# A change to a kernel

A Trainium2 kernel in Tile for eight cores. Each change is traced through the code before it is run; then its result is given, and at the end why.

## The inputs

From the reference program:

~~~python
D_MODEL = 2048
BATCH = 1
SEQ = 512
DEPTH = 1
GRID_W = 64
HEAD_DIM = 128
MIX_WIDTH = D_MODEL
NA_WIDTH = MIX_WIDTH // 2
DA_WIDTH = MIX_WIDTH - NA_WIDTH
NA_HEADS = NA_WIDTH // HEAD_DIM
DA_HEADS = DA_WIDTH // HEAD_DIM
DA_QK_DIM = HEAD_DIM // 2
NA_WIN_ROWS_MAX = 8
NA_WIN_COLS = 16
T5_BUCKETS = 32
T5_MAX_DIST = 128
D_FF = -(-8 * D_MODEL // (3 * 256)) * 256
Q_BLOCK = 128
EPS = 1e-6
PROJ_WIDTH = 3 * NA_WIDTH + 2 * DA_HEADS * 2 * DA_QK_DIM + DA_WIDTH
kernel_name = "hybrid_na_diffattn_adaln_block"
_drawn_inputs = setup_float32
def setup_float32(seed: int = 0) -> dict:
    key = jax.random.key(0)
    ks = jax.random.split(key, 20)
    f32 = jnp.float32
    D = D_MODEL
    nrm = lambda k, shape, s: jax.random.normal(k, shape, f32) * s
    return {
        "x": nrm(ks[0], (BATCH, SEQ, D), 1.0),
        "c": nrm(ks[1], (BATCH, D), 1.0),
        "w_ada": nrm(ks[2], (DEPTH, D, 6 * D), 0.5 * D ** -0.5),
        "b_ada": nrm(ks[3], (DEPTH, 6 * D), 0.01),
        "norm1_g": 1.0 + nrm(ks[4], (DEPTH, D), 0.02),
        "w_in": nrm(ks[5], (DEPTH, D, PROJ_WIDTH), D ** -0.5),
        "na_rpb": nrm(ks[6], (DEPTH, NA_HEADS, 2 * NA_WIN_ROWS_MAX - 1, 2 * NA_WIN_COLS - 1), 0.5),
        "na_out_g": 1.0 + nrm(ks[7], (DEPTH, NA_WIDTH), 0.02),
        "da_lambda": nrm(ks[8], (DEPTH, 4, DA_QK_DIM), 0.1),
        "da_subln_g": 1.0 + nrm(ks[9], (DEPTH, HEAD_DIM), 0.02),
        "t5_table": nrm(ks[10], (T5_BUCKETS, DA_HEADS), 0.5),
        "w_out": nrm(ks[11], (DEPTH, MIX_WIDTH, D), MIX_WIDTH ** -0.5),
        "norm2_g": 1.0 + nrm(ks[12], (DEPTH, D), 0.02),
        "w_gate": nrm(ks[13], (DEPTH, D, D_FF), D ** -0.5),
        "w_up": nrm(ks[14], (DEPTH, D, D_FF), D ** -0.5),
        "w_down": nrm(ks[15], (DEPTH, D_FF, D), D_FF ** -0.5),
        "final_g": 1.0 + nrm(ks[16], (D,), 0.02),
    }
def setup_float32(seed=0):
    import zlib
    import numpy as np
    out = dict(_drawn_inputs(seed))
    spreads = {}
    factors = {'b_ada': 3.978,
     'norm1_g': 8.0,
     'na_out_g': 8.0,
     'da_lambda': 5.745,
     'da_subln_g': 8.0,
     't5_table': 2.825,
     'norm2_g': 8.0,
     'final_g': 2.906}
    for name, (base, spread) in spreads.items():
        noise = np.random.default_rng([zlib.crc32(name.encode()), seed]).standard_normal(out[name].shape)
        drawn = base * np.exp(spread * noise) if base else spread * noise
        out[name] = __import__('jax').numpy.asarray(drawn.astype(out[name].dtype))
    for name, factor in factors.items():
        out[name] = (out[name] * factor).astype(out[name].dtype)
    return out
def setup_inputs():
    return {k: jnp.asarray(v).astype(jnp.bfloat16) for k, v in setup_float32(0).items()}
~~~

## The kernel

This version passes the check below. Parts that the changes do not touch are left out, as marked.

~~~python
import concourse.bass as bass
from concourse import mybir
BF = mybir.dt.bfloat16
HF = mybir.dt.float16
F32 = mybir.dt.float32
AF = mybir.ActivationFunctionType
OP = mybir.AluOpType
AX = mybir.AxisListType
EPS = 1e-6
NEG = -1.0e30
ALL = ("core_a", "core_b", "hbm")
T5_STARTS = [(-511, 15), (-90, 14), (-63, 13), (-45, 12), (-31, 11), (-22, 10), (-15, 9), (-11, 8),
             (-7, 7), (-6, 6), (-5, 5), (-4, 4), (-3, 3), (-2, 2), (-1, 1), (0, 0), (1, 17), (2, 18),
             (3, 19), (4, 20), (5, 21), (6, 22), (7, 23), (8, 24), (12, 25), (16, 26), (23, 27),
             (32, 28), (46, 29), (64, 30), (91, 31), (512, -1)]
def input_shard_spec():
    return {
        "na_rpb": (None, ALL, None, None),
        "na_out_g": (None, ALL),
        "t5_table": (None, ALL),
        "w_out": (None, None, ALL),
        "norm2_g": (None, ALL),
        "w_gate": (None, None, ALL),
        "w_up": (None, None, ALL),
        "w_down": (None, None, ALL),
        "final_g": (ALL,),
    }
def kernel(tc, ins, outs):
    nc = tc.nc
    V, S, G, T, Y = nc.vector, nc.scalar, nc.gpsimd, nc.tensor, nc.sync
    cores = [list(range(8))]
    pid = Y.partition_id()
    out = outs[0][0]
    def dep(a, b, sync=True):
        if not sync:
            return
        tc.add_manual_dep(a.ins, b.ins.name, mybir.DependencyInfo(
            mybir.DependencyClass.Sync if sync else mybir.DependencyClass.NoSync,
            mybir.DependencyReason.DATA), reason="order")
    queue = []
    def load(dst, src, depth=4, after=None):
        i = Y.dma_start(out=dst, in_=src)
        if len(queue) >= depth:
            dep(i, queue[-depth])
        if after is not None:
            dep(i, after)
        queue.append(i)
        return i
    PEo = tc.manual_schedule()
    with (tc.sbuf_pool(name="sb", bufs=1) as sb,
          tc.psum_pool(name="ps", bufs=1) as ps,
          tc.tile_pool(name="dr", bufs=1, space=bass.MemoryType.DRAM) as dr,
          PEo):
        NB = {"pj": 3, "sc": 2, "tr": 2, "mi": 1}
        def bank(shape, dt, name, tag="mi"):
            return ps.tile(shape, dt, name=name, tag=tag, bufs=NB[tag])
        MA = sb.tile([128, 8, 2], F32, name="MA")
        MB = sb.tile([128, 8, 2], F32, name="MB")
        M2 = sb.tile([128, 8, 4], F32, name="M2")
        ODA = sb.tile([128, 8, 512], BF, name="ODA", tag="r6", bufs=2)
        ONA = sb.tile([128, 8, 512], BF, name="ONA", tag="r6", bufs=2)
        SNA = sb.tile([128, 512], BF, name="SNA")
        X2R = sb.tile([128, 2, 8, 2, 256], BF, name="X2R", tag="r7", bufs=1)
        S2R = sb.tile([128, 2, 256], BF, name="S2R")
        arena = sb.tile([128, 12736], BF, name="arena", tag="r5", bufs=1)
        apos = [0]
        def at(n, dt=HF):
            o = apos[0]
            apos[0] += n
            assert apos[0] <= 12736
            return arena[:, o:o + n].bitcast(dt)
        with tc.collective(replica_groups=cores, sems=14, stream="one",
                           shared_outs=[MA[:], MB[:], M2[:], ODA[:], ONA[:], SNA[:], X2R[:], S2R[:]]) as c1:
            S.preload_act_table_set("natural_log_exp_and_others")
            epsc = sb.tile([128, 1], F32, name="epsc")
            V.memset(epsc[:], EPS)
            def rsqrt(dst, src, scale=1.0, bias=None, tmp=None):
                tmp = dst if tmp is None else tmp
                S.activation(tmp, src, AF.Ln, scale=scale, bias=epsc[:] if bias is None else bias)
                S.activation(dst, tmp, AF.Exp, scale=-0.5)
            def gather(cc, k, dst, src, pat="R p f -> S p R f"):
                inc = cc.remote_dma_broadcast_einops(dst, src, remote_sem=cc.sems[k], repeat=pat)
                cc.wait_inc(cc.sems[k], inc, acquire=[dst])
            cg = sb.tile([32, 128], BF, name="cg")
            S.dma_start(out=cg[0:16, :], in_=ins["c"][0].rearrange("(k p) -> k p", p=128))
            S.dma_start(out=cg[16:32, :], in_=ins["norm1_g"][0].rearrange("(k p) -> k p", p=128))
            trow = sb.tile([1, 32], BF, name="trow")
            S.dma_start(out=trow[:], in_=ins["t5_table"][:, :].rearrange("a b -> b a"))
            grow = sb.tile([4, 128], BF, name="grow")
            rp = sb.tile([15, 31], BF, name="rp")
            S.dma_start(out=rp[:], in_=ins["na_rpb"][0, 0])
            wav = ins["w_ada"][0].rearrange("(k p) f -> p k f", p=128)
            poff = pid * 256 + (pid // 4) * 1024
            brow = sb.tile([2, 256], BF, name="brow")
            brow2 = sb.tile([4, 256], BF, name="brow2")
            ad1 = [sb.tile([128, 16, 256], BF, name=f"ad1{s}", tag="r4", bufs=2) for s in range(2)]
            winv = ins["w_in"][0].rearrange("(k p) f -> p k f", p=128)
            SEG = [3072, 4096, 5120, 0, 1024, 2048]
            wi = sb.tile([128, 16, 6, 128], BF, name="wi", tag="r1", bufs=1)
            def load_wi(k0, k1, segs, after=None):
                for s in segs:
                    load(wi[:, k0:k1, s, :], winv[:, k0:k1, bass.ds(pid * 128 + SEG[s], 128)],
                         after=after if s == segs[0] else None)
            def load_ad1(s, h, after=None):
                load(ad1[s][:, 8 * h:8 * h + 8], wav[:, 8 * h:8 * h + 8, bass.ds(poff + 1024 * s, 256)], after=after)
            mps = {}
            xa = sb.tile([128, 4, 2048], BF, name="xa", tag="r2", bufs=2)
            xn = sb.tile([128, 4, 2048], HF, name="xn", tag="r2", bufs=2)
            xv = ins["x"][0].rearrange("(t p) f -> p t f", p=128)
            for t in range(3):
                load(xa[:, t], xv[:, t])
            for s in range(2):
                Y.dma_start(out=brow[s:s + 1, :], in_=ins["b_ada"][:, bass.ds(poff + 1024 * s, 256)])
            load(xa[:, 3], xv[:, 3])
            load_ad1(0, 0)
            load_ad1(0, 1)
            load_wi(0, 4, range(3))
            load_wi(4, 6, range(3))
            lamt = sb.tile([128, 4, 64], BF, name="lamt")
            Y.dma_start(out=lamt[:].rearrange("p a b -> p (a b)"),
                        in_=ins["da_lambda"][:, :, :].rearrange("o a b -> o (a b)").to_broadcast([128, 256]))
            Y.dma_start(out=grow[0:2], in_=ins["norm2_g"][0].rearrange("(k p) -> k p", p=128))
            Y.dma_start(out=grow[2:3], in_=ins["na_out_g"][:, :])
            Y.dma_start(out=grow[3:4], in_=ins["da_subln_g"][:, :])
            Y.dma_start(out=brow2[:], in_=ins["b_ada"][0].rearrange("(s q) -> s q", s=6)[2:6, bass.ds(pid * 256, 256)])
            onesb = sb.tile([128, 128], BF, name="onesb")
            V.memset(onesb[:], 1.0)
            ident = sb.tile([128, 128], BF, name="ident")
            G.affine_select(out=ident[:], in_=onesb[:], pattern=[[-1, 128]], compare_op=OP.is_equal, fill=0.0,
                            base=0, channel_multiplier=1)
            id16 = sb.tile([128, 128], HF, name="id16")
# ... lines 132 to 134 left out
            flip = sb.tile([128, 128], BF, name="flip")
            G.affine_select(out=flip[:], in_=onesb[:], pattern=[[1, 128]], compare_op=OP.is_equal, fill=0.0,
                            base=-127, channel_multiplier=1)
            onef = sb.tile([128, 1], F32, name="onef")
            V.memset(onef[:], 1.0)
            rows_ = {}
            def rowsum(k, dst, sq_, n, nm, perm=None):
                pr = bank([128, n], F32, "pr" + nm, "tr")
                for j in range(len(sq_)):
                    T.matmul(pr[:], lhsT=onesb[:], rhs=sq_[j], start=(j == 0), stop=(j == len(sq_) - 1))
                row = sb.tile([1, n], BF, name="row" + nm, tag="row", bufs=1)
                if perm is None:
                    rows_[nm] = V.tensor_copy(out=row[:], in_=pr[0:1])
                else:
                    o_, i_ = row[:].rearrange("p (r h c) -> p r h c", r=8, h=8), pr[0:1].rearrange("p (h r c) -> p r h c", r=8, h=8)
                    V.tensor_copy(out=o_[:, 0:4], in_=i_[:, 0:4])
                    S.copy(out=o_[:, 4:8], in_=i_[:, 4:8])
                gather(c1, k, dst, row[:], "R p f -> S (R p) f")
            def spread(nm, rows, n):
                pb_ = bank([128, n], F32, "pb" + nm, "tr")
                T.matmul(pb_[:], lhsT=onesb[:], rhs=rows, start=True, stop=True)
                return pb_
            def gemv(dst, w, c0, k0=0, k1=16):
                for k in range(k0, k1):
                    T.matmul(dst, lhsT=w[:, k, c0:c0 + 128], rhs=cs[:, k:k + 1], start=(k == 0), stop=(k == 15))
            Fd = dr.tile([1, 1024], BF, name="Fd")
            Pd = dr.tile([15, 48], BF, name="Pd")
            EB = dr.tile([16, 15, 32], BF, name="EB")
            EA = dr.tile([2, 8, 15, 16], BF, name="EA")
            W5 = at(896, BF)
            tB = at(256, BF).rearrange("p (a b) -> p a b", a=8)
            tA = at(128, BF).rearrange("p (a b) -> p a b", a=8)
            BX = at(384, BF)
            BB, BA = BX[:, 0:256], BX[:, 256:384]
            pda, rda, eb, ea, fda = Pd[:], ins["na_rpb"][0, 0], EB[:], EA[:], Fd[:]
            def tables(n):
                if n == 0:
                    G.dma_start(out=Fd[:], in_=Fr[:])
                    G.dma_start(out=Pd[:], in_=PB[:])
                    for h in range(2):
                        G.dma_start(out=EA[h], in_=bass.AP(rda.tensor, rda.offset + 8 - 8 * h, [[1, 8], [31, 15], [1, 16]]))
                elif n == 1:
                    G.dma_start(out=W5, in_=bass.AP(fda.tensor, fda.offset, [[1, 128], [1, 896]]))
                    G.dma_start(out=EB[:], in_=bass.AP(pda.tensor, pda.offset, [[1, 16], [48, 15], [1, 32]]))
                    for h in range(2):
                        G.dma_start(out=tA[64 * h:64 * h + 64].rearrange("p a b -> p (a b)"),
                                    in_=bass.AP(ea.tensor, ea.offset + (1 - h) * 8 * 240, [[16, 8], [240, 8], [1, 128]]))
                else:
                    for h in range(2):
                        G.dma_start(out=tB[64 * h:64 * h + 64].rearrange("p a b -> p (a b)"),
                                    in_=bass.AP(eb.tensor, eb.offset + h * 8 * 480, [[32, 8], [480, 8], [1, 256]]))
            a1 = sb.tile([128, 16], F32, name="a1")
            def mod1(s):
                M = (MA, MB)[s]
                pm = bank([128, 2], F32, f"pm{s}")
                for h in range(2):
                    gemv(pm[:, h:h + 1], ad1[s], 128 * h)
                mp = sb.tile([128, 2], F32, name=f"mp{s}")
                mps[s] = V.tensor_tensor(out=mp[:], in0=pm[:], in1=bc1[:, :, s], op=OP.add)
                gather(c1, s, M[:], mp[:])
            def modulate(s):
                M = (MA, MB)[s]
                if s == 1:
                    mod_gain(s)
                for k in range(8):
                    kt = 8 * s + k
                    sh = M[:, k // 2, (k % 2):(k % 2) + 1]
                    if k % 4 == 3:
                        S.activation(xT[:, kt], xT[:, kt], AF.Identity, scale=a1[:, kt:kt + 1], bias=sh)
                    else:
                        V.tensor_scalar(out=xT[:, kt], in0=xT[:, kt], scalar1=a1[:, kt:kt + 1], scalar2=sh,
                                        op0=OP.mult, op1=OP.add)
            def mod_gain(s):
                M = (MA, MB)[s]
                V.scalar_tensor_tensor(out=a1[:, 8 * s:8 * s + 8], in0=M[:, 4:8, :].rearrange("p a b -> p (a b)"), scalar=1.0,
                                       in1=gn1[:, 8 * s:8 * s + 8], op0=OP.add, op1=OP.mult)
            xT = sb.tile([128, 16, 512], HF, name="xT", tag="r3", bufs=1)
            ms = sb.tile([128, 4, 2], F32, name="ms")
            rx = sb.tile([128, 4], F32, name="rx")
            CA = 1152
            def x_stat(t):
                S.activation(xn[:, t, 0:CA], xa[:, t, 0:CA], AF.Square, scale=2048.0 ** -0.5, accum_out=ms[:, t, 0:1])
                V.tensor_tensor_reduce(out=xn[:, t, CA:2048], in0=xa[:, t, CA:2048], in1=xa[:, t, CA:2048],
                                       scale=1.0 / 2048, scalar=EPS, op0=OP.mult, op1=OP.add, accum_out=ms[:, t, 1:2])
            def x_rs(t):
                rsqrt(rx[:, t:t + 1], ms[:, t, 0:1], bias=ms[:, t, 1:2])
            def x_tr(t):
                x_sc(t)
                x_tp(t)
            def x_sc(t):
                V.tensor_scalar(out=xn[:, t], in0=xa[:, t], scalar1=rx[:, t:t + 1], scalar2=None, op0=OP.mult)
            def x_tp(t, hs=(0, 1)):
                for h in hs:
                    pt = bank([128, 8, 128], HF, f"pt{t}{h}", (("tr", "sc"), ("tr", "sc"), ("pj", "pj"), ("pj", "sc"))[t][h])
                    for k in range(8):
                        T.transpose(pt[:, k], xn[:, t, (8 * h + k) * 128:(8 * h + k + 1) * 128], id16[:])
                    xp.append(pt)
            def x_ev(t):
                V.tensor_copy(out=xT[:, 0:8, 128 * t:128 * t + 128], in_=xp[2 * t][:])
                S.copy(out=xT[:, 8:16, 128 * t:128 * t + 128], in_=xp[2 * t + 1][:])
            xp = []
            def warm(n, nm):
                pw = bank([128, 512], F32, "pw" + nm)
                for _ in range(n):
                    T.matmul(pw[:], lhsT=ident[:], rhs=xa[:, 0, 0:512], start=True, stop=True)
# ... lines 240 to 246 left out
            ec = sb.tile([128, 16], F32, name="ec")
            S.activation(ec[:], pc[:, 0:16], AF.Exp, scale=-1.0)
            V.tensor_scalar(out=ec[:], in0=ec[:], scalar1=1.0, scalar2=None, op0=OP.add)
            V.reciprocal(out=ec[:], in_=ec[:])
            cs = sb.tile([128, 16], HF, name="cs")
            V.tensor_tensor(out=cs[:], in0=pc[:, 0:16], in1=ec[:], op=OP.mult)
            gn1 = sb.tile([128, 16], F32, name="gn1")
            V.tensor_copy(out=gn1[:], in_=pc[:, 16:32])
            Fr = sb.tile([1, 1024], BF, name="Fr", tag="row", bufs=1)
            for (s0, b), (s1, _) in zip(T5_STARTS[:-1], T5_STARTS[1:]):
                G.tensor_copy(out=Fr[:, s0 + 511:s1 + 511], in_=trow[:, b:b + 1].to_broadcast([1, s1 - s0]))
            G.memset(Fr[:, 1023:1024], 0.0)
            x_rs(1)
# ... lines 260 to 263 left out
            x_rs(2)
            pb1 = bank([128, 2, 2], F32, "pb1", "pj")
            for h in range(2):
                T.matmul(pb1[:, h], lhsT=brow[:, 128 * h:128 * h + 128], rhs=ident[0:2, 0:2], start=True, stop=True)
            x_sc(2)
            warm(1, "2")
            x_tp(2, (0,))
            bc1 = sb.tile([128, 2, 2], F32, name="bc1")
# ... lines 272 to 279 left out
            load_ad1(1, 1)
            load_wi(6, 8, range(3))
            load_wi(8, 12, range(3))
            load_wi(12, 16, range(3))
            for hh in range(2):
                load_wi(8 * hh, 8 * hh + 4, range(3, 6))
                load_wi(8 * hh + 4, 8 * hh + 8, range(3, 6))
            xo = sb.tile([128, 4, 256], BF, name="xo", tag="xo")
            load(xo[:], xv[:, :, bass.ds(pid * 256, 256)])
            ad2 = [sb.tile([128, 16, 512], BF, name="ad2a", tag="ffa"), sb.tile([128, 16, 256], BF, name="ad2b", tag="ffb")]
            def load_ad2(t, j, s):
                for h in range(2):
                    load(t[:, 8 * h:8 * h + 8, 256 * j:256 * j + 256], wav[:, 8 * h:8 * h + 8, bass.ds(pid * 256 + 2048 * s, 256)])
            load_ad2(ad2[0], 0, 2)
            load_ad2(ad2[0], 1, 4)
            load_ad2(ad2[1], 0, 3)
            x_tp(3)
            warm(2, "3")
            x_ev(2)
            PB = sb.tile([15, 48], BF, name="PB")
            V.memset(PB[:], NEG)
            V.tensor_copy(out=PB[:, 15:31], in_=rp[:, 7:23])
            tables(0)
            x_ev(3)
            mod_gain(0)
            hT = xT
            pqd, pkd = bank([128, 512], F32, "pqd", "pj"), bank([128, 512], F32, "pkd", "pj")
            pvd = bank([128, 4, 128], F32, "pvd", "pj")
            def dk(k0, k1):
                for k in range(k0, k1):
                    T.matmul(pqd[:], lhsT=wi[:, k, 0], rhs=hT[:, k], start=(k == 0), stop=(k == 15))
                    T.matmul(pkd[:], lhsT=wi[:, k, 1], rhs=hT[:, k], start=(k == 0), stop=(k == 15))
                    for t in range(4):
                        T.matmul(pvd[:, t], lhsT=hT[:, k, 128 * t:128 * t + 128], rhs=wi[:, k, 2], start=(k == 0 and t == 0),
                                 stop=(k == 15), skip_group_check=True)
            modulate(0)
            dk(0, 4)
# ... lines 317 to 321 left out
            wo = sb.tile([128, 16, 256], BF, name="wo", tag="r4", bufs=2)
            wov = ins["w_out"][0].rearrange("(k p) f -> p k f", p=128)
            for h in (1, 0):
                load(wo[:, 8 * h:8 * h + 8], wov[:, 8 * h:8 * h + 8])
            gu = [sb.tile([128, 5, 1408], BF, name=f"gu{q}", tag="r2", bufs=2) for q in range(2)]
            gu.append(sb.tile([128, 6, 1408], BF, name="gu2", tag="r1", bufs=1))
            wgv = ins["w_gate"][0].rearrange("(k p) f -> p k f", p=128)
            wuv = ins["w_up"][0].rearrange("(k p) f -> p k f", p=128)
            def load_gu(q, k0, n, depth):
                k = 5 * q + k0
                load(gu[q][:, k0:k0 + n, 0:704], wgv[:, k:k + n], depth, rows_.get("x0", rows_.get("xo0")))
                load(gu[q][:, k0:k0 + n, 704:1408], wuv[:, k:k + n], depth)
# ... lines 334 to 337 left out
            lm = sb.tile([128, 2, 64], F32, name="lm", tag="f1", bufs=3)
            lr = sb.tile([128, 2], F32, name="lr")
            V.tensor_tensor(out=lm[:], in0=lamt[:, 0:4:2], in1=lamt[:, 1:4:2], op=OP.mult)
            V.tensor_reduce(out=lr[:], in_=lm[:], axis=AX.X, op=OP.add)
            le = sb.tile([128, 2], F32, name="le")
            S.activation(le[:], lr[:], AF.Exp)
            nlam = sb.tile([128, 1], F32, name="nlam")
# ... lines 345 to 348 left out
            def unflip(t, c0, c1, e):
                pf = bank([128, c1 - c0], F32, f"pf{c0}", "tr")
                T.matmul(pf[:], lhsT=flip[:], rhs=t[:, c0:c1], start=True, stop=True)
                if e is V:
                    V.tensor_copy(out=t[:, c0:c1], in_=pf[:])
                else:
                    S.copy(out=t[:, c0:c1], in_=pf[:])
# ... lines 356 to 369 left out
            gcol = sb.tile([128, 4], F32, name="gcol")
            bc2 = sb.tile([128, 2, 4], F32, name="bc2")
            g08 = sb.tile([128, 1], F32, name="g08")
            def gcols():
                V.tensor_copy(out=gcol[:], in_=pg[:, 0:4])
                V.tensor_copy(out=bc2[:], in_=pg[:, 4:12].rearrange("p (h s) -> p h s", h=2))
                V.tensor_scalar(out=g08[:], in0=gcol[:, 3:4], scalar1=0.8, scalar2=None, op0=OP.mult)
# ... lines 377 to 379 left out
            od = sb.tile([128, 512], BF, name="od")
            nmx = sb.tile([128, 4, 2], F32, name="nmx")
            sm = sb.tile([128, 4, 2], F32, name="sm")
            def bias_max(s_, b, m):
                V.tensor_tensor_reduce(out=s_, in0=s_, in1=b, scale=-1.0, scalar=3.0e38, op0=OP.add, op1=OP.min, accum_out=m)
            def da_scores(qt):
                for m in range(2):
                    s_ = bank([128, 512], F32, f"sd{qt}{m}", "sc")
                    T.matmul(s_[:], lhsT=qd[:, m, 128 * qt:128 * qt + 128], rhs=kd, start=True, stop=True)
                    bias_max(s_[:], W5[:, 384 - 128 * qt:896 - 128 * qt], nmx[:, qt, m:m + 1])
                    S.activation(pbuf[m][qt % 2], s_[:], AF.Exp, scale=-1.0, bias=nmx[:, qt, m:m + 1], accum_out=sm[:, qt, m:m + 1])
            def da_diag(qt):
                d = dg[qt % 2]
                V.reciprocal(out=sm[:, qt], in_=sm[:, qt])
                V.tensor_scalar(out=d[:, 0], in0=id16[:], scalar1=sm[:, qt, 0:1], scalar2=None, op0=OP.mult)
                V.tensor_scalar(out=d[:, 1], in0=id16[:], scalar1=nlam[:], scalar2=sm[:, qt, 1:2], op0=OP.mult, op1=OP.mult)
            def da_mix(qt):
                d = dg[qt % 2]
                pt = bank([128, 4, 128], F32, f"ptd{qt}", "tr")
                first = None
                for k in range(4):
                    for m in range(2):
                        a = T.matmul(pt[:, k], lhsT=pbuf[m][qt % 2][:, 128 * k:128 * k + 128], rhs=d[:, m],
                                     start=(k == 0 and m == 0), stop=(m == 1), skip_group_check=True)
                        if first is None:
                            first = a
                        elif m == 0:
                            dep(a, first, False)
                S.copy(out=aT[:, :, 128 * qt:128 * qt + 128], in_=pt[:])
            obuf = [at(128) for _ in range(2)]
            ssd = sb.tile([128, 4], F32, name="ssd")
# ... lines 411 to 413 left out
            def da_out(qt):
                po = mi[:, 128 * (qt % 3):128 * (qt % 3) + 128]
                for k in range(4):
                    T.matmul(po, lhsT=aT[:, k, 128 * qt:128 * qt + 128], rhs=vd[:, k], start=(k == 0), stop=(k == 3),
                             skip_group_check=True)
                pos[qt] = po
            def da_sq(qt):
                S.activation(obuf[qt % 2], pos[qt], AF.Square, scale=128.0 ** -0.5, accum_out=ssd[:, qt:qt + 1])
                rsqrt(ssd[:, qt:qt + 1], ssd[:, qt:qt + 1])
            def da_fin(qt):
                ob = obuf[qt % 2]
                V.tensor_scalar(out=ob, in0=pos[qt], scalar1=ssd[:, qt:qt + 1], scalar2=None, op0=OP.mult)
            def da_tr(qt):
                ob = obuf[qt % 2]
                pt = bank([128, 128], HF, f"pto{qt}", "tr")
                T.transpose(pt[:], ob, id16[:])
                ots[qt] = pt
            def da_ev(qt):
                pt = ots[qt]
                V.tensor_scalar(out=od[:, 128 * qt:128 * qt + 128], in0=pt[:], scalar1=g08[:, 0:1], scalar2=None, op0=OP.mult)
            g1c = sb.tile([128, 2], F32, name="g1c")
            m2p = sb.tile([128, 4], F32, name="m2p")
            xTo = sb.tile([128, 2, 512], BF, name="xTo")
            mq = [(n, z) for n in (4, 5, 0, 1, 2, 3) for z in range(2)]
            def mod2(cnt):
                for _ in range(cnt):
                    n, z = mq.pop(0)
                    i, h = n // 2, n % 2
                    a, j = ((0, 0), (0, 1), (1, 0))[i]
                    gemv(pm2[:, n:n + 1], ad2[a], 256 * j + 128 * h, 8 * z, 8 * z + 8)
            def mod2_done():
                V.scalar_tensor_tensor(out=m2p[:, 0:2], in0=pm2[:, 2:4], scalar=1.0, in1=bc2[:, :, 2], op0=OP.add, op1=OP.add)
                V.tensor_tensor(out=m2p[:, 0:2], in0=m2p[:, 0:2], in1=gcol[:, 0:2], op=OP.mult)
                V.tensor_tensor(out=m2p[:, 2:4], in0=pm2[:, 4:6], in1=bc2[:, :, 1], op=OP.add)
            pqn, pkn = bank([128, 512], F32, "pqn", "pj"), bank([128, 512], F32, "pkn", "pj")
            pvn = bank([128, 512], F32, "pvn", "pj")
            kn_ = [0]
            def nk(n):
                for k in range(kn_[0], kn_[0] + n):
                    for p, s in ((pqn, 3), (pkn, 4), (pvn, 5)):
                        T.matmul(p[:], lhsT=wi[:, k, s], rhs=hT[:, k], start=(k == 0), stop=(k == 15))
                kn_[0] += n
            S.copy(out=vd, in_=pvd[:])
            da_scores(0)
            gcols()
            nk(4)
            for qt in range(4):
                da_diag(qt)
                if qt > 0:
                    da_fin(qt - 1)
                da_mix(qt)
                if qt > 0:
                    da_tr(qt - 1)
                    da_ev(qt - 1)
                if qt == 2:
                    gather(c1, 3, ODA[:, :, 0:256], od[:, 0:256])
                if qt < 3:
                    da_scores(qt + 1)
                    nk(1)
                    da_out(qt)
                    da_sq(qt)
                    nk((3, 3, 2)[qt])
            nk(1)
            mod2(2)
            da_out(3)
            qn = qd[:, 0]
            kn = at(512)
            vn = at(512).rearrange("p (a b) -> p a b", a=4)
            vnT = at(512)
            S.activation(qn.rearrange("p (h r c) -> p h r c", h=8, r=8), pqn[:].rearrange("p (r h c) -> p h r c", r=8, h=8),
                         AF.Copy, scale=128.0 ** -0.5)
            V.tensor_copy(out=kn.rearrange("p (h r c) -> p h r c", h=8, r=8),
                          in_=pkn[:].rearrange("p (r h c) -> p h r c", r=8, h=8))
            S.copy(out=vnT.rearrange("p (h r c) -> p h r c", h=8, r=8), in_=pvn[:].rearrange("p (r h c) -> p h r c", r=8, h=8))
            nmn = sb.tile([128, 4], F32, name="nmn")
            smn = sb.tile([128, 4], F32, name="smn")
            wd = [sb.tile([128, 11, 256], BF, name=f"wd{q}", tag=("r4" if q < 2 else "r6"), bufs=2) for q in range(4)]
            wdv = ins["w_down"][0]
            def load_wd(q):
                for R in (2 * q, 2 * q + 1):
                    z = R % 2
                    load(wd[q][:, 5 * z:5 * z + 5], wdv[704 * R:704 * R + 640].rearrange("(i p) f -> p i f", p=128))
                    load(wd[q][64 * z:64 * z + 64, 10], wdv[704 * R + 640:704 * R + 704])
            pnb = [at(256) for _ in range(4)]
            pTn = [at(256).rearrange("p (a b) -> p a b", a=2) for _ in range(4)]
            dgn = [at(128) for _ in range(4)]
            sns = [bank([128, 256], F32, f"sn{j}", "sc") for j in range(2)]
            s23 = bank([128, 2, 256], F32, "s23", "pj")
            sns += [s23[:, 0], s23[:, 1]]
            def na_scores(j):
                s_ = sns[j]
                if j == 0:
                    T.matmul(s_[0:64, 0:128], lhsT=qn[:, 0:64], rhs=kn[:, 0:128], start=True, stop=True)
                    T.matmul(s_[64:128, 0:128], lhsT=qn[:, 448:512], rhs=kn[:, 384:512], start=True, stop=True)
                else:
                    T.matmul(s_[:], lhsT=qn[:, 128 * j - 64:128 * j + 64], rhs=kn[:, 128 * j - 128:128 * j + 128],
                             start=True, stop=True, skip_group_check=True)
            def na_max(j):
                w = 128 if j == 0 else 256
                bias_max(sns[j][:, 0:w], BA if j == 0 else BB, nmn[:, j:j + 1])
            def na_exp(j):
                w = 128 if j == 0 else 256
                s_ = sns[j]
                S.activation(pnb[j][:, 0:w], s_[:, 0:w], AF.Exp, scale=-1.0, bias=nmn[:, j:j + 1], accum_out=smn[:, j:j + 1])
            def na_diag(j):
                V.reciprocal(out=smn[:, j:j + 2], in_=smn[:, j:j + 2])
                for z in (j, j + 1):
                    V.tensor_scalar(out=dgn[z], in0=id16[:], scalar1=smn[:, z:z + 1], scalar2=None, op0=OP.mult)
            def na_mix(j):
                w = 128 if j == 0 else 256
                pt = bank([128, 2, 128], F32, f"ptn{j}", ("tr", "sc", "sc", "tr")[j])
                for b in range(w // 128):
                    T.matmul(pt[:, b], lhsT=pnb[j][:, 128 * b:128 * b + 128], rhs=dgn[j], start=True, stop=True)
                if j % 2 == 0:
                    V.tensor_copy(out=pTn[j][:, 0:w // 128], in_=pt[:, 0:w // 128])
                else:
                    S.copy(out=pTn[j][:, 0:w // 128], in_=pt[:, 0:w // 128])
            sqn = sb.tile([128, 512], BF, name="sqn", tag="sq", bufs=2)
            def na_out(j):
                pT = pTn[j]
                if j == 0:
                    T.matmul(pon[:, 0:64], lhsT=vn[:, 0], rhs=pT[:, 0, 0:64], start=True, stop=True)
                    T.matmul(pon[:, 448:512], lhsT=vn[:, 3], rhs=pT[:, 0, 64:128], start=True, stop=True)
                else:
                    for b in range(2):
                        T.matmul(pon[:, 128 * j - 64:128 * j + 64], lhsT=vn[:, j - 1 + b], rhs=pT[:, b],
                                 start=(b == 0), stop=(b == 1))
            xos = {}
            def xown_pe(j):
                pt = bank([128, 4, 128], BF, f"pxo{j}", "sc")
                for t in range(4):
                    T.transpose(pt[:, t], xo[:, t, 128 * j:128 * j + 128], ident[:])
                xos[j] = pt
            def xown_ev(j):
                pt = xos[j]
                rows_[f"xo{j}"] = V.tensor_copy(out=xTo[:, j], in_=pt[:].rearrange("p a b -> p (a b)"))
            base = sb.tile([128, 2, 512], F32, name="base", tag="k4")
            pmd = {}
            def da_bmm(th, j, n=8):
                if (th, j) not in pmd:
                    pmd[th, j] = [bank([128, 256], F32, f"pmd{th}{j}", "pj"), 0]
                pd, r0 = pmd[th, j]
                for R in range(r0, r0 + n):
                    T.matmul(pd[:], lhsT=wo[:, 8 + R, 128 * j:128 * j + 128], rhs=ODA[:, R, 256 * th:256 * th + 256],
                             start=(R == 0), stop=(R == 7))
                pmd[th, j][1] += n
            def da_bev(th, j):
                V.scalar_tensor_tensor(out=base[:, j, 256 * th:256 * th + 256], in0=pmd[th, j][0][:], scalar=g1c[:, j:j + 1],
                                       in1=xTo[:, j, 256 * th:256 * th + 256], op0=OP.mult, op1=OP.add)
            na_scores(0)
            na_max(0)
            na_scores(1)
            na_max(1)
            na_scores(2)
            na_scores(3)
            na_max(2)
            na_max(3)
            for j in range(4):
                na_exp(j)
            pvt = bank([128, 4, 128], HF, "pvt", "tr")
            for b in range(4):
                T.transpose(pvt[:, b], vnT[:, 128 * b:128 * b + 128], id16[:])
            mod2(2)
            pon = bank([128, 512], F32, "pon", "pj")
            na_diag(0)
            da_bmm(0, 0, 4)
            na_mix(0)
            na_mix(1)
            S.copy(out=vn, in_=pvt[:])
            na_diag(2)
            da_bmm(0, 0, 2)
# ... lines 585 to 593 left out
            onp = sb.tile([128, 512], BF, name="onp")
            pn_nat = pon[:].rearrange("p (h r c) -> p r h c", h=8, r=8)
            on_nat = onp[:].rearrange("p (r h c) -> p r h c", r=8, h=8)
            V.tensor_scalar(out=on_nat[:, 0:4], in0=pn_nat[:, 0:4], scalar1=gcol[:, 2:3], scalar2=None, op0=OP.mult)
            gather(c1, 5, ONA[:, :, 0:256], onp[:, 0:256])
            da_fin(3)
            S.activation(sqn[:], pon[:], AF.Square)
            S.activation(on_nat[:, 4:8], pn_nat[:, 4:8], AF.Copy, scale=gcol[:, 2:3])
            da_bmm(0, 1, 5)
            da_tr(3)
            da_ev(3)
            rowsum(7, SNA[0:8], [sqn[:]], 512, "n", True)
            gather(c1, 4, ODA[:, :, 256:512], od[:, 256:512])
            gather(c1, 6, ONA[:, :, 256:512], onp[:, 256:512])
# ... lines 608 to 619 left out
            x2p = sb.tile([128, 2, 2, 256], BF, name="x2p")
            sqx = [sb.tile([128, 2, 256], BF, name=f"sqx{th}", tag="sq", bufs=2) for th in range(2)]
            x2ps, xg = {}, {}
            def na_proj(th, j):
                pd = bank([128, 256], F32, f"pmn{th}{j}", "pj")
                for R in range(8):
                    T.matmul(pd[:], lhsT=wo[:, R, 128 * j:128 * j + 128], rhs=ONA[:, R, 256 * th:256 * th + 256],
                             start=(R == 0), stop=(R == 7))
                x2ps[th, j] = pd
            def x2_mul(th, j):
                t_ = sb.tile([128, 256], F32, name=f"tm{th}{j}", tag="f1", bufs=3)
                V.scalar_tensor_tensor(out=t_[:], in0=x2ps[th, j][:], scalar=g1c[:, j:j + 1],
                                       in1=rn[:, 256 * th:256 * th + 256], op0=OP.mult, op1=OP.mult)
                xg[th, j] = t_
            def x2_add(th, j):
                V.tensor_tensor(out=x2p[:, th, j], in0=xg[th, j][:], in1=base[:, j, 256 * th:256 * th + 256], op=OP.add)
            def x2_sq(th, j):
                S.activation(sqx[th][:, j], x2p[:, th, j], AF.Square)
            def x2_send(th, j):
                gather(c1, 8 + 2 * th + j, X2R[:, th, :, j], x2p[:, th, j])
            def x2_sums(th):
                rowsum(12 + th, S2R[0:8, th], [sqx[th][:, 0], sqx[th][:, 1]], 256, f"x{th}")
            rn = sb.tile([128, 512], F32, name="rn")
# ... lines 643 to 670 left out
            ad2c = sb.tile([128, 16, 256], BF, name="ad2c", tag="r4", bufs=2)
            for h in range(2):
                load(ad2c[:, 8 * h:8 * h + 8], wav[:, 8 * h:8 * h + 8, bass.ds(pid * 256 + 2048 * 5, 256)])
            gfb = sb.tile([128, 256], BF, name="gfb")
            Y.dma_start(out=gfb[:], in_=ins["final_g"][:].rearrange("(o f) -> o f", o=1).to_broadcast([128, 256]))
            load_wd(0)
            r2s = [sb.tile([128, 256], HF, name=f"r2b{th}") for th in range(2)]
            def norm2(th):
                pb_ = spread(f"x{th}", S2R[:, th], 256)
                t_ = sb.tile([128, 256], F32, name=f"ln{th}", tag="f1", bufs=3)
                rsqrt(r2s[th][:], pb_[:], scale=1.0 / 2048, tmp=t_[:])
            h2 = sb.tile([128, 16, 512], BF, name="h2", tag="r3", bufs=1)
            KO = [0, 2, 1, 4, 3, 6, 5, 8, 7, 9, 10, 12, 14, 11, 13, 15]
            hts = {}
            def h2_tt(th, k):
                t_ = sb.tile([128, 256], BF, name=f"ht{th}{k}", tag="ht", bufs=3)
                V.tensor_tensor(out=t_[:], in0=X2R[:, th, k // 2, k % 2], in1=r2s[th][:], op=OP.mult)
                hts[k] = t_
            def h2_mod(th, k):
                o_ = h2[:, k, 256 * th:256 * th + 256]
                sc_, bi_ = M2[:, k // 2, k % 2:k % 2 + 1], M2[:, k // 2, 2 + k % 2:3 + k % 2]
                if (k // 2) % 2 == 1:
                    S.activation(o_, hts[k][:], AF.Identity, scale=sc_, bias=bi_)
                else:
                    V.tensor_scalar(out=o_, in0=hts[k][:], scalar1=sc_, scalar2=bi_, op0=OP.mult, op1=OP.add)
            def make_h2(th, i0=0, i1=16):
                for k in KO[i0:i1]:
                    h2_tt(th, k)
                    h2_mod(th, k)
# ... lines 700 to 714 left out
            g2b = sb.tile([128, 256], F32, name="g2b")
            for q in range(1, 4):
                load_wd(q)
            sdum = sb.tile([128, 1], F32, name="sdum")
            x2t = sb.tile([128, 4, 256], BF, name="x2t", tag="xo")
            def x2_tok(t):
                pt = bank([128, 2, 128], BF, f"px{t}", "tr")
                for j in range(2):
                    T.transpose(pt[:, j], x2p[:, t // 2, j, 128 * (t % 2):128 * (t % 2) + 128], ident[:])
                V.tensor_copy(out=x2t[:, t], in_=pt[:].rearrange("p a b -> p (a b)"))
            make_h2(0, 8, 16)
            gu5 = sb.tile([128, 16, 128], BF, name="gu5", tag="k4")
            def gu5_copy(q):
                n = gu[q].shape[1]
                for z in range(2):
                    G.tensor_copy(out=gu5[:, 5 * q:5 * q + n, 64 * z:64 * z + 64], in_=gu[q][:, :, 640 + 704 * z:704 + 704 * z])
            for j in range(2):
                x2_sq(1, j)
            def mm(pt, th, i, k):
                w = gu[min(k // 5, 2)][:, k - 5 * min(k // 5, 2)]
                r = h2[:, k, 256 * th:256 * th + 256]
                if i < 5:
                    a = T.matmul(pt[:, 0], lhsT=w[:, 128 * i:128 * i + 128], rhs=r, start=(k == KO[0]), stop=(k == KO[-1]))
                    b = T.matmul(pt[:, 1], lhsT=w[:, 704 + 128 * i:832 + 128 * i], rhs=r, start=False, stop=(k == KO[-1]),
                                 skip_group_check=True)
                    if k == KO[0]:
                        dep(b, a, False)
                else:
                    T.matmul(pt[:, 0], lhsT=gu5[:, k], rhs=r,
                             start=(k == KO[0]), stop=(k == KO[-1]))
# ... lines 745 to 756 left out
        FFa = [sb.tile([128, 4, 8, 256], BF, name="FFa0", tag="ffa")]
        FFb = [sb.tile([128, 17, 256], BF, name="FFb0", tag="ffb")]
        FF1 = sb.tile([128, 49, 256], BF, name="FF1", tag="r5", bufs=1)
        FFa.append(FF1[:, 0:32].rearrange("p (i r) f -> p i r f", i=4))
        FFb.append(FF1[:, 32:49])
        with tc.collective(replica_groups=cores, sems=12, stream="one", shared_outs=[FFa[0][:], FFb[0][:], FF1[:]]) as c2:
            def finish_ff(cc, k, pt, th, i):
                n = 128 if i < 5 else 64
                s_ = sb.tile([128, 256], BF, name=f"sl{th}{i}", tag="sl", bufs=2)
                S.activation(s_[0:n], pt[0:n, 0], AF.Silu)
                f_ = sb.tile([128, 256], BF, name=f"fp{th}{i}", tag=("fp", "ht")[i % 2], bufs=(2, 3)[i % 2])
# ... lines 768 to 770 left out
                else:
                    u_ = sb.tile([64, 256], F32, name=f"u{th}", tag="f1", bufs=3)
# ... lines 773 to 780 left out
            def rest(th, i):
                pt = bank([128, 2, 256], F32, f"gu{th}{i}", "sc" if i % 2 == 0 else "pj")
                for k in KO:
                    mm(pt, th, i, k)
                finish_ff(c2, 6 * th + i, pt, th, i)
# ... lines 786 to 789 left out
            g2c = sb.tile([128, 2], F32, name="g2c")
            V.tensor_tensor(out=g2c[:], in0=pgc[:], in1=bc2[:, :, 3], op=OP.add)
            g2d = sb.tile([128, 2, 128], HF, name="g2d")
# ... lines 793 to 803 left out
        FINS = sb.tile([128, 4136], F32, name="FIN", tag="r7", bufs=1)
        FIN = FINS[:, 0:3096].rearrange("p (t r f) -> p t r f", t=3, r=8)
        FIN3 = [FINS[:, 3096 + 520 * h:3616 + 520 * h].rearrange("p (r f) -> p r f", r=8) for h in range(2)]
        ot = sb.tile([128, 4, 2048], BF, name="ot", tag="r3", bufs=1)
        S.preload_act_table_set("natural_log_exp_and_others")
        with tc.collective(replica_groups=cores, sems=5, stream="one", shared_outs=[FINS[:]]) as c3:
            def down(pd, t, c0, c1):
                th, o = t // 2, 128 * (t % 2)
                n = 0
                for i in range(5):
                    for R in range(8):
                        a = FFa[th][:, i, R, o:o + 128] if i < 4 else FFb[th][:, R, o:o + 128]
                        T.matmul(pd, lhsT=a, rhs=wd[R // 2][:, 5 * (R % 2) + i, c0:c1], start=(n == 0), stop=False)
                        n += 1
                for q in range(4):
                    T.matmul(pd, lhsT=FFb[th][:, 9 + 2 * q, o:o + 128], rhs=wd[q][:, 10, c0:c1], start=False, stop=(q == 3))
            def x3_send(pd, t, c0, c1, dst, k):
                n = c1 - c0
                nm = f"{t}{c0}"
                t_ = sb.tile([128, n], F32, name="t1" + nm, tag="f1", bufs=3)
                V.tensor_tensor(out=t_[:], in0=pd, in1=g2b[:, c0:c1], op=OP.mult)
                x3 = sb.tile([128, n], F32, name="x3" + nm, tag="f1", bufs=3)
                V.tensor_tensor(out=x3[:], in0=t_[:], in1=x2t[:, t, c0:c1], op=OP.add)
                fp = sb.tile([128, n // 2 + 1], F32, name="fin" + nm, tag="fin", bufs=2)
                S.activation(t_[:], x3[:], AF.Square, accum_out=fp[:, n // 2:n // 2 + 1])
                i = V.tensor_tensor(out=fp[:, 0:n // 2].bitcast(BF), in0=x3[:], in1=gfb[:, c0:c1], op=OP.mult)
                gather(c3, k, dst, fp[:], "R p f -> S p R f")
                return i
            def row_scale(t, sums):
                ss = sb.tile([128, 2], F32, name=f"ss{t}")
                for h, v in enumerate(sums):
                    V.tensor_reduce(out=ss[:, h:h + 1], in_=v, axis=AX.XY, op=OP.add)
                rf = sb.tile([128, 1], F32, name=f"rf{t}")
                if len(sums) == 2:
                    V.tensor_tensor(out=ss[:, 0:1], in0=ss[:, 0:1], in1=ss[:, 1:2], op=OP.add)
                rsqrt(rf[:], ss[:, 0:1], scale=1.0 / 2048)
                return rf
            def full(t):
                pd = bank([128, 256], F32, f"pdn{t}", "pj")
                down(pd[:], t, 0, 256)
                return x3_send(pd[:], t, 0, 256, FIN[:, t], t)
            def half(h):
                pd = bank([128, 128], F32, f"pdn3{h}", "pj")
                down(pd[:], 3, 128 * h, 128 * h + 128)
                return x3_send(pd[:], 3, 128 * h, 128 * h + 128, FIN3[h], 3 + h)
            def norm(t):
                rf = row_scale(t, [FIN[:, t, :, 128:129]])
                V.tensor_scalar(out=ot[:, t].rearrange("p (r f) -> p r f", f=256),
                                in0=FIN[:, t, :, 0:128].bitcast(BF), scalar1=rf[:, 0:1], scalar2=None, op0=OP.mult)
            def store(t):
                return Y.dma_start(out=out[128 * t:128 * t + 128, :], in_=ot[:, t])
# ... lines 855 to 872 left out
~~~

## The check

Each version is built for the chip and then run in the instruction-level simulator with its race detector on. The run must end, and the outputs must be finite and agree with the reference within bounds. A version can fail by a data race, a semaphore race, a deadlock, NaN or inf, wrong values, a read of memory that it has not written, or a refusal by the build. The simulator fills memory that was never written with NaN and refuses most reads of bytes that still belong to an earlier tile. Tile gives a tile its slot at its first write; tiles of one tag take their slots in the order in which the code first writes them, while other ready work may be reordered; a deadlock over slots is found when the kernel is built. The race detector takes semaphore waits and drains, with what follows from them, as order. Queue order serves between TensorE's matmuls and transposes, except in the row-tile case below; on another engine it does not order a compute instruction's write after an earlier compute instruction's read, whatever the distance. It also counts as data races, when nothing orders them, two engines on one PSUM bank and 32-partition quadrant, reads included; two matmuls from different row tiles of one tiling mode into one bank and quadrant; and two Pool instructions in which different Q7 cores both read or both write the same 16 partitions, the cores being counted from each operand's start partition. A wait on an engine's compute instruction covers its earlier compute instructions. Most reads of SBUF or PSUM bytes last written under another tensor's name are refused, padding included.

## Change 1, to the kernel above

~~~diff
--- before.py
+++ after.py
@@ -116,13 +116,6 @@
             load_ad1(0, 1)
             load_wi(0, 4, range(3))
             load_wi(4, 6, range(3))
-            lamt = sb.tile([128, 4, 64], BF, name="lamt")
-            Y.dma_start(out=lamt[:].rearrange("p a b -> p (a b)"),
-                        in_=ins["da_lambda"][:, :, :].rearrange("o a b -> o (a b)").to_broadcast([128, 256]))
-            Y.dma_start(out=grow[0:2], in_=ins["norm2_g"][0].rearrange("(k p) -> k p", p=128))
-            Y.dma_start(out=grow[2:3], in_=ins["na_out_g"][:, :])
-            Y.dma_start(out=grow[3:4], in_=ins["da_subln_g"][:, :])
-            Y.dma_start(out=brow2[:], in_=ins["b_ada"][0].rearrange("(s q) -> s q", s=6)[2:6, bass.ds(pid * 256, 256)])
             onesb = sb.tile([128, 128], BF, name="onesb")
             V.memset(onesb[:], 1.0)
             ident = sb.tile([128, 128], BF, name="ident")
@@ -138,6 +131,8 @@
             onef = sb.tile([128, 1], F32, name="onef")
             V.memset(onef[:], 1.0)
             rows_ = {}
+            PB = sb.tile([15, 48], BF, name="PB")
+            V.memset(PB[:], NEG)
             def rowsum(k, dst, sq_, n, nm, perm=None):
                 pr = bank([128, n], F32, "pr" + nm, "tr")
                 for j in range(len(sq_)):
@@ -280,6 +275,13 @@
             load_ad1(1, 1)
             load_wi(6, 8, range(3))
             load_wi(8, 12, range(3))
+            lamt = sb.tile([128, 4, 64], BF, name="lamt")
+            Y.dma_start(out=lamt[:].rearrange("p a b -> p (a b)"),
+                        in_=ins["da_lambda"][:, :, :].rearrange("o a b -> o (a b)").to_broadcast([128, 256]))
+            Y.dma_start(out=grow[0:2], in_=ins["norm2_g"][0].rearrange("(k p) -> k p", p=128))
+            Y.dma_start(out=grow[2:3], in_=ins["na_out_g"][:, :])
+            Y.dma_start(out=grow[3:4], in_=ins["da_subln_g"][:, :])
+            Y.dma_start(out=brow2[:], in_=ins["b_ada"][0].rearrange("(s q) -> s q", s=6)[2:6, bass.ds(pid * 256, 256)])
             load_wi(12, 16, range(3))
             for hh in range(2):
                 load_wi(8 * hh, 8 * hh + 4, range(3, 6))
@@ -296,8 +298,6 @@
             x_tp(3)
             warm(2, "3")
             x_ev(2)
-            PB = sb.tile([15, 48], BF, name="PB")
-            V.memset(PB[:], NEG)
             V.tensor_copy(out=PB[:, 15:31], in_=rp[:, 7:23])
             tables(0)
             x_ev(3)
@@ -448,12 +448,26 @@
             pqn, pkn = bank([128, 512], F32, "pqn", "pj"), bank([128, 512], F32, "pkn", "pj")
             pvn = bank([128, 512], F32, "pvn", "pj")
             kn_ = [0]
-            def nk(n):
+            def nk(n, which="qkv"):
                 for k in range(kn_[0], kn_[0] + n):
-                    for p, s in ((pqn, 3), (pkn, 4), (pvn, 5)):
-                        T.matmul(p[:], lhsT=wi[:, k, s], rhs=hT[:, k], start=(k == 0), stop=(k == 15))
-                kn_[0] += n
+                    for p, s, c in ((pqn, 3, "q"), (pkn, 4, "k"), (pvn, 5, "v")):
+                        if c in which:
+                            T.matmul(p[:], lhsT=wi[:, k, s], rhs=hT[:, k], start=(k == 0), stop=(k == 15))
+                if "v" in which:
+                    kn_[0] += n
             S.copy(out=vd, in_=pvd[:])
+            qn = qd[:, 0]
+            kn = at(512)
+            vn = at(512).rearrange("p (a b) -> p a b", a=4)
+            vnT = at(512)
+            def na_scores(j):
+                s_ = sns[j]
+                if j == 0:
+                    T.matmul(s_[0:64, 0:128], lhsT=qn[:, 0:64], rhs=kn[:, 0:128], start=True, stop=True)
+                    T.matmul(s_[64:128, 0:128], lhsT=qn[:, 448:512], rhs=kn[:, 384:512], start=True, stop=True)
+                else:
+                    T.matmul(s_[:], lhsT=qn[:, 128 * j - 64:128 * j + 64], rhs=kn[:, 128 * j - 128:128 * j + 128],
+                             start=True, stop=True, skip_group_check=True)
             da_scores(0)
             gcols()
             nk(4)
@@ -472,18 +486,16 @@
                     nk(1)
                     da_out(qt)
                     da_sq(qt)
-                    nk((3, 3, 2)[qt])
-            nk(1)
+                    if qt < 2:
+                        nk(3)
+                    else:
+                        nk(3, "qk")
+            sns = [bank([128, 256], F32, f"sn{j}", ("sc", "sc", "pj", "pj")[j]) for j in range(4)]
+            for j in range(4):
+                na_scores(j)
+            nk(3, "v")
             mod2(2)
             da_out(3)
-            qn = qd[:, 0]
-            kn = at(512)
-            vn = at(512).rearrange("p (a b) -> p a b", a=4)
-            vnT = at(512)
-            S.activation(qn.rearrange("p (h r c) -> p h r c", h=8, r=8), pqn[:].rearrange("p (r h c) -> p h r c", r=8, h=8),
-                         AF.Copy, scale=128.0 ** -0.5)
-            V.tensor_copy(out=kn.rearrange("p (h r c) -> p h r c", h=8, r=8),
-                          in_=pkn[:].rearrange("p (r h c) -> p h r c", r=8, h=8))
             S.copy(out=vnT.rearrange("p (h r c) -> p h r c", h=8, r=8), in_=pvn[:].rearrange("p (r h c) -> p h r c", r=8, h=8))
             nmn = sb.tile([128, 4], F32, name="nmn")
             smn = sb.tile([128, 4], F32, name="smn")
@@ -497,17 +509,6 @@
             pnb = [at(256) for _ in range(4)]
             pTn = [at(256).rearrange("p (a b) -> p a b", a=2) for _ in range(4)]
             dgn = [at(128) for _ in range(4)]
-            sns = [bank([128, 256], F32, f"sn{j}", "sc") for j in range(2)]
-            s23 = bank([128, 2, 256], F32, "s23", "pj")
-            sns += [s23[:, 0], s23[:, 1]]
-            def na_scores(j):
-                s_ = sns[j]
-                if j == 0:
-                    T.matmul(s_[0:64, 0:128], lhsT=qn[:, 0:64], rhs=kn[:, 0:128], start=True, stop=True)
-                    T.matmul(s_[64:128, 0:128], lhsT=qn[:, 448:512], rhs=kn[:, 384:512], start=True, stop=True)
-                else:
-                    T.matmul(s_[:], lhsT=qn[:, 128 * j - 64:128 * j + 64], rhs=kn[:, 128 * j - 128:128 * j + 128],
-                             start=True, stop=True, skip_group_check=True)
             def na_max(j):
                 w = 128 if j == 0 else 256
                 bias_max(sns[j][:, 0:w], BA if j == 0 else BB, nmn[:, j:j + 1])
@@ -560,12 +561,8 @@
             def da_bev(th, j):
                 V.scalar_tensor_tensor(out=base[:, j, 256 * th:256 * th + 256], in0=pmd[th, j][0][:], scalar=g1c[:, j:j + 1],
                                        in1=xTo[:, j, 256 * th:256 * th + 256], op0=OP.mult, op1=OP.add)
-            na_scores(0)
             na_max(0)
-            na_scores(1)
             na_max(1)
-            na_scores(2)
-            na_scores(3)
             na_max(2)
             na_max(3)
             for j in range(4):
@@ -574,9 +571,9 @@
             for b in range(4):
                 T.transpose(pvt[:, b], vnT[:, 128 * b:128 * b + 128], id16[:])
             mod2(2)
-            pon = bank([128, 512], F32, "pon", "pj")
             na_diag(0)
             da_bmm(0, 0, 4)
+            pon = bank([128, 512], F32, "pon", "pj")
             na_mix(0)
             na_mix(1)
             S.copy(out=vn, in_=pvt[:])
~~~

### Trace

1. Hunks in order.
 - The `lamt`, `grow` and `brow2` loads leave the early part of the Y queue.
 - `PB` and its memset move up, before `rowsum`.
 - The same five loads reappear between `load_wi(8, 12, range(3))` and `load_wi(12, 16, range(3))`.
 - The old `PB` lines go; `V.tensor_copy(out=PB[:, 15:31]...)` stays.
 - `nk` gains `which`; `qn`, `kn`, `vn`, `vnT` and `na_scores` move above `da_scores(0)`.
 - The loop tail becomes `nk(3)` or `nk(3, "qk")`; `sns` becomes four banks (sc, sc, pj, pj), four `na_scores` run, then `nk(3, "v")`. The old `qn`/`kn` definitions go, and with them the `S.activation(qn...)` and `V.tensor_copy(out=kn...)` lines.
 - The old `sns`, `s23`, `na_scores` definitions go; the old `na_scores` calls go.
 - `pon` is created after `da_bmm(0, 0, 4)`.

2. Moved loads. Does a reader now stand before its writer? `lamt` is read by `V.tensor_tensor(out=lm[:], in0=lamt[:, 0:4:2]...)`, far below the new place. `grow` and `brow2` reach the printed code only through `pg`, read in `gcols`; the lines that fill `pg` are left out. The five `Y.dma_start` calls do not enter `queue`, so the depth-4 chain of `load` is unchanged. No printed reader precedes the new place.

3. `PB`. The memset fills 15 x 48 with NEG, then 15:31 is overwritten from `rp[:, 7:23]`, then `tables(0)` reads `PB`. Writer order among the three is the same, and Tile tracks the dependencies. The early memset needs nothing. This closes.

4. `nk` count. `nk(4)` covers k 0..3, counter 4. At qt 0, `nk(1)` and `nk(3)` bring it to 8; at qt 1, to 12. At qt 2, `nk(1)` brings it to 13. Then `nk(3, "qk")` runs k 13, 14, 15 on `pqn` and `pkn`, counter left at 13. `nk(3, "v")` runs k 13..15 on `pvn` and sets 16. Each of the three groups has start at k=0 and stop at k=15 exactly once. Sixteen steps per projection: the sums are complete.

5. PSUM slots. Tag pj has three: `pqn`, `pkn`, `pvn` hold them. Can `sn2` and `sn3` get slots before `pvn` is finished? After the change, are `pqn` and `pkn` still read anywhere? Their only printed readers were the two removed evacuations, so their last accessors are the k=15 matmuls, which stand before `na_scores(2)` on TensorE. `sn2` takes the slot of `pqn` and `sn3` that of `pkn`; the write over them follows in TensorE order. In sc, `sn0` and `sn1` follow `sd30` and `sd31`, whose readers are the Exp activations in `da_scores(3)`, and those need nothing from `na_scores`. Next in pj comes `pmd00`, which replaces `pvn` after the `vnT` copy, then `pon`, which replaces `sn2` after `na_exp(2)`. The new position of `pon` matches first-write order, as `da_bmm(0, 0, 4)` writes first and `na_out` later. No cycle appears.

6. That release of `pqn` and `pkn` without a reader is the suspicious fact. `na_scores(j)` reads `lhsT=qn[:, ...]` and `rhs=kn[:, ...]`. Who writes those bytes?
 - `qn = qd[:, 0]` is the tile half read by `da_scores` as `qd[:, m, ...]` with m=0. It is written for the DA heads in a left-out part above, and holds DA queries. The line which replaced them, `S.activation(qn.rearrange(...), pqn[:]...)`, is among the minus lines and no plus line brings it back.
 - `kn = at(512)` takes a fresh run of the arena: `at` advances `apos[0]` by 512 and never hands the same offset out again. Its one writer was `V.tensor_copy(out=kn.rearrange(...), in_=pkn[:]...)`, also a minus line. The name `kn` is created only at the new place, so left-out lines above it cannot write through that name.

7. Could a left-out line below write `kn` in time? All four `na_scores` calls stand directly after the `sns` line, and nothing is left out in the printed text between the definition of `kn` and those calls: `da_scores(0)`, `gcols()`, `nk(4)`, the qt loop, and `sns` are all visible. In the loop the writes go to `sm`, `dg`, `aT`, `obuf`, `pbuf`, `od`, `ODA` and the PSUM banks. `obuf` is another, earlier `at(128)` run. The helpers `da_diag`, `da_fin`, `da_mix`, `da_tr`, `da_ev`, `da_out`, `da_sq` are printed too, and none names `kn`.

8. Could the bytes of `kn` have been written earlier through `arena`? The arena is the first tile of tag r5 with bufs=1; `FF1`, the other r5 tile, comes after the first collective. The printed writers all use views from `at` at lower offsets (`W5`, `tB`, `tA`, `BX`, `obuf` and the unseen DA views). So the 1024 bytes per partition at `kn` have no printed writer at all.

9. First trip: `na_scores(0)` issues `T.matmul(s_[0:64, 0:128], lhsT=qn[:, 0:64], rhs=kn[:, 0:128], ...)`, reading 128 columns of `kn` in all 128 partitions, none written. Memory never written holds NaN. A middle trip, j=2, reads `kn[:, 128:384]`; the last, j=3, reads `kn[:, 256:512]`. All 512 columns are read unwritten, on every schedule.

10. Downstream, `bias_max` would leave NaN in the scores `s_`, and Exp would carry it into `smn`, so NaN would follow into `ONA` if the run went on. Even with `kn` filled, `qn` would hold DA queries and the scores would be wrong. Both come after the unwritten read.

11. Remaining places. Operand legality: `sns[j][:, 0:w]` now slices a tile instead of a view, with the same fp32 PSUM shape; `sn0` writes only columns 0:128, and `na_max(0)` reads w=128. Both halves of the partitions are written, as 0:64 and 64:128. `vnT` is still copied from `pvn` after `nk(3, "v")`. Arena growth is zero, since the same four views are only allotted earlier relative to `pnb`.

12. Ranking. The read of `kn` by the first matmul of `na_scores(0)` is certain and is met first; NaN spreading and stale `qn` are consequences or later. The slots, counts and moved loads close. The forecast is a failure by a read of memory never written.

Verdict before the run: it reads memory that it has not written, or goes out of bounds (chance of passing: 2 in 100).

### Result

The version read memory that it had not written, or went out of bounds.

~~~text
concourse.bass_interp.WorkerFailure: Worker process crashed during simulation: 1 (exit code 1), 2 (exit code 1), 3 (exit code 1), 4 (exit code 1), 5 (exit code 1), 6 (exit code 1), 7 (exit code 1), 8 (exit code 1)
Worker 1 raised RuntimeError: Attempt to read data for sbuf tensor arena_114 (id: 14) accessed memory that's uninitialized
(The other workers' errors are in this exception's `raised`, and on stderr.)
~~~

## Trying a fix

Steps 6 and 9 found this fault: `arena_114` is the tile `arena`, and the unwritten bytes are those of `kn`. Both deleted evacuations must return after `nk(3, "qk")` and before `na_scores`: `kn` from `pkn`, `qn` from `pqn`. The `vnT` and `vn` copies still stand.

~~~diff
--- before.py
+++ after.py
@@ -491,4 +491,8 @@
                     else:
                         nk(3, "qk")
+            S.activation(qn.rearrange("p (h r c) -> p h r c", h=8, r=8), pqn[:].rearrange("p (r h c) -> p h r c", r=8, h=8),
+                         AF.Copy, scale=128.0 ** -0.5)
+            V.tensor_copy(out=kn.rearrange("p (h r c) -> p h r c", h=8, r=8),
+                          in_=pkn[:].rearrange("p (r h c) -> p h r c", r=8, h=8))
             sns = [bank([128, 256], F32, f"sn{j}", ("sc", "sc", "pj", "pj")[j]) for j in range(4)]
             for j in range(4):
~~~

Both copies follow the k=15 matmuls and the last `da_scores` read of `qd`, so all 512 columns of `qn` and `kn` are filled first. `sn2` and `sn3` now wait for these copies to free two pj banks; neither copy needs `pvn`, so no cycle shows. No arena space is added. The remaining risk is a second fault in the left-out lines around `da_bmm` and `pon`, which the early stop would have hidden. Chance of passing: 90 in 100.

The patched version passed the check.

The pass confirms that restoring both copies cures the fault and that the moved loads, the early `PB` and the four `sns` banks hold in the simulator; the patched version was not run on a chip. Neither copy was tested alone. The change stays whole. Both copies stand after the qt loop, directly before the `sns` banks and the score matmuls. No other printed place needs mending.

## Why change 1 failed

The deciding rule comes from the check's statement: a version can fail by a read of memory that it has not written. Tile can order a read only after writes that exist in the program. Before the change, the two copies out of `pqn` and `pkn` stood above the first `na_scores` call, and that protected these lines. A chip would be harmed too, by the code: the scores would be formed from whatever bytes lie there and from DA queries (not run).

The trace in hindsight. Step 6 decided it, and steps 8 and 9 hold with it. Some details of the trace are false, without effect on the verdict. Step 5 names only the Exp activations as readers of `sd30` and `sd31`, but `bias_max` reads them too, before the Exp. Step 7's list of writes in the loop omits `nmx` and `ssd`. Step 11 counts four allotted views where `at` hands out three (`kn`, `vn` and `vnT`; `qn` is `qd[:, 0]`). It also says that `sns[j]` was a view before the change, which holds only for j = 2 and 3.

The closing of the moved loads in step 2 and the offsets in step 8 rested partly on left-out lines. The stale queries of step 10 are mended as well, since the patched version writes `qn` before the scores. Its pass settles the doubts about the loads and the slots for the simulator.

To carry over. When a change moves consumers earlier and deletes a block that defined names and also filled them, check that each filling instruction, not only each name, reappears before the first read, or that another write fills the same bytes by then.
